# A change to a kernel

A Trainium2 kernel in raw Bass. Each change is traced through the code before it is run; then its result is given, and at the end why.

## The inputs

From the reference program:

~~~python
D_MODEL = 1024
BATCH = 1
SEQ = 256
DEPTH = 1
DEC_BATCH = 8
DEC_SEQ = 1
PAST_LEN = 2048
PAGE_SIZE = 128
MLA_HEADS = 8
Q_LORA = 256
KV_LORA = 128
QK_NOPE = 128
QK_ROPE = 64
V_HEAD = 128
ROPE_THETA = 10000.0
ATTN_SCALE = (QK_NOPE + QK_ROPE) ** -0.5
Q_BLOCK = 128
GLA_HEADS = 4
GLA_DK = 128
GLA_DV = 256
GLA_RANK = 16
GLA_TAU = 16.0
GLA_CHUNK = 64
N_MEM = 256
MEM_HEADS = 4
MEM_HEAD_DIM = 128
N_EXPERTS = 32
TOP_K = 4
D_FF = 1024
SWIGLU_LIMIT = 7.0
SWIGLU_ALPHA = 1.702
EPS = 1e-6
MLA_V_WIDTH = MLA_HEADS * V_HEAD
GLA_K_WIDTH = GLA_HEADS * GLA_DK
GLA_V_WIDTH = GLA_HEADS * GLA_DV
MEM_WIDTH = MEM_HEADS * MEM_HEAD_DIM
IN_SPLITS = (Q_LORA, KV_LORA, QK_ROPE, GLA_K_WIDTH, GLA_K_WIDTH, GLA_V_WIDTH, GLA_V_WIDTH, GLA_RANK, D_MODEL, D_MODEL)
D_IN = Q_LORA + KV_LORA + QK_ROPE + 2 * GLA_K_WIDTH + 2 * GLA_V_WIDTH + GLA_RANK + 2 * D_MODEL
kernel_name = "hybrid_mla_gla_moe_decode_step"
~~~

The reference program's inputs, by name, type and shape:

~~~text
x_prompt: float32 [1, 256, 1024]
x_sample: float32 [8, 1, 1024]
cache_kv_latent: float32 [1, 160, 128, 128]
cache_k_rope: float32 [1, 160, 128, 64]
state_gla: float32 [1, 8, 4, 128, 256]
cache_mem_k: float32 [1, 8, 256, 4, 128]
cache_mem_v: float32 [1, 8, 256, 4, 128]
page_table: int32 [8, 16]
mem_prompt: float32 [1, 256, 1024]
g_attn: float32 [1, 1024]
w_in: float32 [1, 1024, 5584]
g_q: float32 [1, 256]
g_kv: float32 [1, 128]
w_uq: float32 [1, 256, 1536]
w_uk: float32 [1, 128, 8, 128]
w_uv: float32 [1, 128, 8, 128]
w_a2: float32 [1, 16, 512]
b_a: float32 [1, 512]
g_gla: float32 [1, 256]
w_o_mla: float32 [1, 1024, 1024]
w_o_gla: float32 [1, 1024, 1024]
w_out: float32 [1, 1024, 1024]
g_mem: float32 [1, 1024]
w_mk: float32 [1, 1024, 512]
w_mv: float32 [1, 1024, 512]
g_cross: float32 [1, 1024]
w_mq: float32 [1, 1024, 512]
w_mo: float32 [1, 512, 1024]
g_ffn: float32 [1, 1024]
w_router: float32 [1, 1024, 32]
b_router: float32 [1, 32]
w_gate_up: float32 [1, 32, 1024, 2048]
b_gate_up: float32 [1, 32, 2048]
w_down: float32 [1, 32, 1024, 1024]
b_down: float32 [1, 32, 1024]
g_final: float32 [1024]
~~~

## The kernel

This version passes the check below. Parts that the changes do not touch are left out, as marked.

~~~python
from contextlib import ExitStack
import numpy as np
import concourse.bass as bass
from concourse import mybir
ALU = mybir.AluOpType
ACT = mybir.ActivationFunctionType
F32 = mybir.dt.float32
I32 = mybir.dt.int32
U32 = mybir.dt.uint32
AX = mybir.AxisListType.X
P = 128
D = 1024
KC = D // P
PROMPT, SAMPLE = 256, 8
T = PROMPT + SAMPLE
TILES = [(0, 128), (128, 128), (256, 8)]
H_MLA, NOPE, ROPE, LORA = 8, 128, 64, 128
H_GLA, DK, DV, CH = 4, 128, 256, 64
NCH = PROMPT // CH
H_MEM, NMEM = 4, 256
NE, TOPK, DFF = 32, 4, 1024
CAP = 64
SEATS = CAP - SAMPLE
# ... lines 24 to 26 left out
ATTN_SCALE = float((NOPE + ROPE) ** -0.5)
MEM_SCALE = float(P ** -0.5)
# ... lines 29 to 34 left out
GAINS = {"g_attn": 0, "g_mem": 8, "g_cross": 16, "g_ffn": 24, "g_final": 32, "g_q": 40, "g_kv": 42, "g_gla": 43, "b_a": 45}
N_GAINS = 49
CONSTS = {}
for _name, _n in [("ident", 128), ("ones", 128), ("count", 64), ("seat", 1), ("before", 128), ("rot", 128), ("cos", T), ("sin", T),
                  ("carry", PROMPT), ("causal", 384), ("upto", 64), ("spread", 128),
                  ("within", 2), ("pick", 8 * 32)]:
    CONSTS[_name] = (sum(n for _, n in CONSTS.values()), _n)
N_CONST = sum(n for _, n in CONSTS.values())
# ... lines 43 to 48 left out
def constants():
# ... lines 50 to 65 left out
    pos = np.concatenate([np.arange(PROMPT), np.full(SAMPLE, PAST)]).astype(f)
# ... lines 67 to 70 left out
    put("count", np.tile(np.concatenate([np.arange(SEATS), OWN_SEAT + np.arange(SAMPLE)]).astype(f), (P, 1)))
# ... lines 72 to 98 left out
LI = {n: i for i, n in enumerate(LIN)}
NORM_CHUNKS = {3: 2, 4: 1, 1: 1}
BY_CHUNK = ()
TURN = (["gains0", "gains1", "uk0", "uk1"] + [f"m{c}" for c in range(8)]
# ... lines 103 to 105 left out
        + [f"xk{b}_{g}" for b in range(8) for g in range(2)] + ["xp0", "xp1", "xst", "xp2", "xp3"]
        + ["cwt"])
TI = {n: i for i, n in enumerate(TURN)}
RING = [("in_a", "kr"), ("uq", "qr3"), ("mk", "mk3"), ("mv", "mv1"), ("gv0", "gv3"), ("gq", "gq3"), ("gk", "gk3"), ("gv1", "gv7"),
        ("uv", "uv7"), ("gg0", "gg3"), ("gg1", "gg7"), ("zm0", "zm3"), ("zm1", "zm7"), ("zg0", "zg3"), ("zg1", "zg7"),
        ("om0", "om3"), ("om1", "om7"), ("og0", "og3"), ("og1", "og7"), ("wo0", "wo3"), ("wo1", "wo7"), ("mq", "mq3"), ("mo", "mo7")]
RI = {n: i for i, (n, _) in enumerate(RING)}
# ... lines 113 to 120 stand in the diff
def build(nc, ins, outs, consts, gains):
    (x_prompt, x_sample, cache_lat, cache_rope, state_gla, mem_k_in, mem_v_in, page_table, mem_prompt, w_in,
     w_uq, w_uk, w_uv, w_a2, w_o_mla, w_o_gla, w_out, w_mk, w_mv, w_mq, w_mo,
     w_router, b_router, w_gate_up, b_gate_up, w_down, b_down) = ins
    (y_prompt, y_sample, o_lat_p, o_rope_p, o_state_p, o_memk_p, o_memv_p, o_lat_s, o_rope_s, o_state_s) = outs
    ctx = ExitStack()
    with ctx:
        sems = {}
        def S(name):
            if name not in sems:
                sems[name] = ctx.enter_context(nc.semaphore("s_" + name))
            return sems[name]
        def sb(name, n, dt=F32, p=P):
            return ctx.enter_context(nc.sbuf_tensor(name, [p, n], dt))
        B = [ctx.enter_context(nc.psum_tensor(f"bank{i}", [P, 512], F32)) for i in range(8)]
        TURN_BANKS, SCORE_BANK = [B[5], B[6]], B[7]
        SCORE_BANKS = [B[7], B[4]]
# ... lines 138 to 150 left out
        def slot(n):
            if n < RING_SLOTS:
                return ring[:, n * SLOT:(n + 1) * SLOT]
            o = {6: MOE_END, 7: 0, 8: MOE_END + SLOT, 9: MOE_END + 2 * SLOT}[n]
            return A[:, o:o + SLOT]
        def view(o, n, b=None):
            v = A[:, o:o + n]
            return v if b is None else v.rearrange("p (a b) -> p a b", b=b)
        X = ring[:, 4 * SLOT:6 * SLOT]
        def xview(o, n, b=None):
            v = X[:, o:o + n]
            return v if b is None else v.rearrange("p (a b) -> p a b", b=b)
# ... lines 163 to 174 left out
        rstd = small(T, T)
        past_max = small(4, 2)
        past_bias, past_sum, past_own, past_inv = (small(2) for _ in range(4))
# ... lines 178 to 183 left out
        def both_halves(keys, at, j, rows, c, block):
            v = keys[j][rows, 32 * c:32 * c + 32]
            return bass.AP(v.tensor, v.offset, [list(v.ap[0]), [at[j + 4] - at[j], 2], [block, 8], [1, 32]])
# ... lines 187 to 193 left out
        past = slot(3).rearrange("p (g n) -> p g n", g=2)
        q_blocks = past[:, 1, :].rearrange("p (g n) -> p g n", g=2)[:, :, 0:768].rearrange("p g (c j k) -> p g c j k", c=6, j=4)
        PAST_BANKS = [B[4], B[5], B[6], B[7]]
# ... lines 197 to 200 left out
        def lin_bank(name):
            return B[LI[name] % 4]
        def turn_bank(name):
            return B[7] if name == "cwt" else TURN_BANKS[TI[name] % 2]
# ... lines 205 to 217 left out
        def w_ready(eng, name):
            n = RI[name]
            eng.wait_ge(S(f"slot{RING_SLOT[n]}_loaded"), 16 * (len(before_in_slot(n)) + 1))
        x_tok = xview(0, 3072, D)
        m_tok = xview(3072, 2048, D)
# ... lines 223 to 225 left out
        X_BANK = [B[i] for i in (0, 1, 2, 3, 7, 4, 5, 6)]
# ... lines 227 to 235 left out
        QUERY_BLOCKS = [(1, slice(0, 256)), (0, slice(256, 384))]
# ... lines 237 to 245 left out
        v_tok = xview(0, 2048, D)
# ... lines 247 to 249 left out
        k_rows = slot(3)[0:64, 0:2048].rearrange("p (b n) -> p b n", b=SAMPLE)
        def row_parts(name):
# ... lines 252 to 254 left out
            if name == "ks":
                return [(ks_tok[32 * g:32 * g + SAMPLE, :], SAMPLE, (256 * g, 256 * g + 256)) for g in range(2)]
# ... lines 257 to 260 left out
            return [(vs_tok[32 * g:32 * g + SAMPLE, :], SAMPLE, (0, 512))]
        o_tok = view(12608, 2048, D)
# ... lines 263 to 276 left out
        hn_tok = view(4160, 3072, D)
# ... lines 278 to 284 left out
        hT = moe_buf(512, P)
        sel = moe_buf(3 * 2 * CAP, 2 * CAP)
        wsel = moe_buf(3 * 2 * CAP, 2 * CAP)
        pick_b = moe_buf(2 * CAP, CAP)
# ... lines 289 to 297 left out
        y_rows = moe_buf(1024)
# ... lines 299 to 303 left out
        weights = gate[:, 108:204].rearrange("p (t e) -> p t e", e=NE)
        top8 = up[:, 108:132].rearrange("p (t k) -> p t k", k=8)
        top_sum = up[:, 132:138]
        y_tok = view(4160, 3072, D)
        g_rows, y_junk, y_mean = slot(8)[:, 0:D], slot(9)[:, 0:3072].rearrange("p (i n) -> p i n", n=512), slot(8)[:, D:D + 16]
        Y_BANK = [[B[0], B[1]], [B[2], B[5]], [B[6], B[7]]]
        ROWS = [(tt, g) for g in range(2) for tt in range(3)]
        def row_bank(i):
            return B[5 + i % 3]
        def hn_part(i):
            tt, g = ROWS[i]
            n = TILES[tt][1]
# ... lines 316 to 320 left out
        def _(sp):
            def into(n, nk, cols):
                return slot(n)[:, 0:nk * cols].rearrange("p (c n) -> p c n", c=nk)
# ... lines 324 to 328 left out
            for half in range(2):
                for name, w, at in (("gv", w_in, C_GV), ("gg", w_in, C_GG), ("zm", w_in, C_ZM), ("zg", w_in, C_ZG),
                                    ("om", w_o_mla, 0), ("og", w_o_gla, 0), ("wo", w_out, 0)):
                    trunk[f"{name}{half}"] = (w_cols(w, at + 512 * half, 512), 8, 512)
            sp.dma_start(C[:], consts[:, 0:KEPT]).then_inc(S("units_loaded"), 16)
            sp.dma_start(gain_rows[0:N_GAINS, :], gains).then_inc(S("gains_loaded"), 16)
            for tt, (t0, n) in enumerate(TILES):
                src = x_prompt[0, t0:t0 + n, :] if tt < 2 else x_sample[:, 0, :]
                sp.dma_start(x_tok[0:n, tt, :], src).then_inc(S("x_loaded"), 16)
            for n, (name, _) in enumerate(RING):
                if name == "zm0":
                    sp.wait_ge(S("kv_sample"), 8)
                elif before_in_slot(n):
                    lin_full(sp, RING[before_in_slot(n)[-1]][1])
                src, nk, cols = trunk[name]
                sp.dma_start(into(RING_SLOT[n], nk, cols), src).then_inc(S(f"slot{RING_SLOT[n]}_loaded"), 16)
                if name == "in_a":
                    sp.dma_start(m_tok, mem_prompt[0].rearrange("(t p) d -> p t d", p=P)).then_inc(S("mem_loaded"), 16)
                    sp.dma_start(table, consts[:, KEPT:]).then_inc(S("const_loaded"), 16)
                    sp.dma_start(wuk, w_uk[0].rearrange("r h n -> r (h n)")).then_inc(S("uk_loaded"), 16)
            def load_expert(n, rows, used=None):
                if used is not None:
                    sp.wait_ge(S(f"slot{n}_used"), used)
                sp.dma_start(slot(n).rearrange("p (c n) -> p c n", n=rows.shape[-1]), rows).then_inc(S(f"slot{n}_loaded"), 16)
# ... lines 353 to 356 left out
            def down_of(e, h):
                if isinstance(e, int):
                    return w_down[0, e].rearrange("(h p c) n -> p h c n", p=P, h=2)[:, h]
                return w_down[0, bass.ds(e, 1)].rearrange("o (h p c) n -> p (o h) c n", p=P, h=2)[:, h]
            def load_gate_up(e, odd, used, first=0, last=4):
                for j in range(first, last):
                    load_expert(GATE_UP_SLOT[j][odd], gate_up_of(e, j), used)
            def load_down(e, used):
                for h in range(2):
                    load_expert(DOWN_SLOT[h], down_of(e, h), used)
            def loads_of_pass(p):
                load_gate_up(2, 0, p * (NE // 2 + 1) + 1)
                load_gate_up(3, 1, p * (NE // 2) + 1)
                load_down(1, p * N_DOWN + 1)
                with sp.Fori(1, NE // 4) as q:
                    load_gate_up(2 * q + 2, 0, p * (NE // 2 + 1) + q + 1, 0, 3)
                    load_down(2 * q, p * N_DOWN + 2 * q)
                    load_gate_up(2 * q + 2, 0, p * (NE // 2 + 1) + q + 1, 3, 4)
# ... lines 375 to 388 stand in the diff
            lin_full(sp, last_reader[1])
            load_expert(1, gate_up_of(0, 1))
            lin_full(sp, last_reader[2])
            load_expert(2, gate_up_of(0, 2))
            lin_full(sp, "xs")
            load_expert(6, gate_up_of(0, 3))
            lin_full(sp, "xpv1")
            load_expert(4, gate_up_of(1, 0))
            load_expert(5, gate_up_of(1, 1))
            lin_full(sp, last_reader[0])
            load_expert(0, gate_up_of(1, 2))
            sp.wait_ge(S("square_sums"), 5)
            sp.wait_ge(S("stored"), 16 * 7)
            load_expert(7, gate_up_of(1, 3))
            lin_full(sp, "lg")
            sp.wait_ge(S("rows_turned"), 6)
            for h in range(2):
                load_expert(DOWN_SLOT[h], down_of(0, h))
            loads_of_pass(0)
            sp.wait_ge(S("npass"), 1)
            npass = sp.value_load(whole[0:1, 0:1], min_val=1, max_val=MAX_PASS)
            with sp.If(npass > 1):
                with sp.Fori(1, npass) as p:
                    load_gate_up(0, 0, p * (NE // 2 + 1))
                    load_gate_up(1, 1, p * (NE // 2))
                    load_down(0, p * N_DOWN)
                    loads_of_pass(p)
            sp.wait_ge(S(f"slot{DOWN_SLOT[0]}_used"), npass * N_DOWN)
            r = GAINS["g_final"]
            sp.dma_start(g_rows, gains[r:r + KC, :].rearrange("(o c) p -> o (c p)", o=1).to_broadcast([P, D])).then_inc(S("g_rows"), 16)
# ... lines 419 to 424 stand in the diff
        def _(pool):
            pool.dma_start(pages[0:16, 0:8].bitcast(I32), page_table.rearrange("b j -> j b"), allow_slow_non_contiguous=True)\
                .then_inc(S("pages_loaded"), 16)
            pool.wait_ge(S("x_loaded"), 48)
# ... lines 429 to 445 left out
            for n in range(16):
# ... lines 447 to 449 left out
                if n == 7:
                    turned(pool, "ckvt")
                    turned(pool, "krt")
                    for tt, (t0, m) in enumerate(TILES):
# ... lines 454 to 491 left out
            pool.wait_ge(S("y_rows"), 4)
            pool.dma_start(y_rows[0:32, :], b_down[0]).then_inc(S("b_down"), 16)
# ... lines 494 to 499 left out
        def _(pe):
# ... lines 501 to 506 left out
            def lin(name, parts, width, m=P):
                open_bank(name)
                for j, (l, r) in enumerate(parts):
                    mm = nc.tensor.matmul(lin_bank(name)[0:m, 0:width], l, r, start=(j == 0), stop=(j == len(parts) - 1))
                mm.then_inc(S("product_full"), 1)
            def turn(name, parts):
# ... lines 513 to 517 left out
                for at, src in parts:
                    k, m = src.shape[0], src.shape[-1]
                    r = src.base_partition()
                    mm = nc.tensor.transpose(turn_bank(name)[0:m, at:at + k], src, ident[r:r + k, r:r + k])
                mm.then_inc(S("turn_full"), 1)
            def norm(k, src, nchunk, width, groups=1):
                pe.wait_ge(S("squares"), squares_before(k) + 1)
                for g in range(groups):
                    for c in range(nchunk):
                        mm = nc.tensor.matmul(B[4 + g][:, 0:width], ones, src[:, (g * nchunk + c) * width:(g * nchunk + c + 1) * width],
                                              start=(c == 0), stop=(c == nchunk - 1))
                mm.then_inc(S("square_sums"), 1)
            def norm_chunk(k, c, width=T):
                pe.wait_ge(S("squares"), squares_before(k) + c + 1)
                mm = nc.tensor.matmul(B[4][:, 0:width], ones, squares[:, c * width:(c + 1) * width], start=(c == 0), stop=(c == KC - 1))
                if c == KC - 1:
                    mm.then_inc(S("square_sums"), 1)
            def w(name, nk, cols):
                return slot(RING_SLOT[RI[name]])[:, 0:nk * cols].rearrange("p (c n) -> p c n", c=nk)
            def project(names, ring_name, nk, cols, rhs, width=T, m=P, first=0):
                w_ready(pe, ring_name)
                for j, name in enumerate(names):
# ... lines 540 to 550 left out
            for c in range(KC):
                if c >= 6:
                    turned(pe, f"gains{c - 6}")
                for tt, (t0, n) in enumerate(TILES):
# ... lines 555 to 571 left out
            pe.wait_ge(S("rstd"), 1)
# ... lines 573 to 647 left out
            def early(*numbers):
                for n in numbers:
                    if n < len(EARLY):
                        group, at = [("gv0", 0), ("gq", 4), ("gk", 8), ("gv1", 12)][n // 4]
# ... lines 652 to 696 left out
            def pair_scores(k):
# ... lines 698 to 705 left out
                for qb, cols in QUERY_BLOCKS:
                    for odd in range(2):
                        half = slice(ROPE * odd, ROPE * odd + ROPE)
# ... lines 709 to 819 left out
            for tt in range(2):
                for pair in range(2):
                    name = f"go{2 * tt + pair}"
                    open_bank(name)
                    for h in (2 * pair, 2 * pair + 1):
                        at = DV * (h % 2)
# ... lines 826 to 851 left out
            for c in range(KC):
                project([f"wo{c}"], f"wo{c // 4}", 8, 512, mla_out, first=128 * (c % 4))
                pe.wait_ge(S(f"memory{c}"), 16)
                for g in range(2):
                    turn(f"xk{c}_{g}", [(NMEM * i + P * t, Kx[:, c, t, P * (2 * g + i):P * (2 * g + i) + P]) for i in range(2) for t in range(2)])
# ... lines 857 to 939 left out
            def turn_row_tile(i):
                tt, g = ROWS[i]
                t0, n = TILES[tt]
# ... lines 943 to 947 left out
            def keep_clock(n):
                for _ in range(n):
                    nc.tensor.transpose(B[3][:, 0:P], ident, ident)
# ... lines 951 to 956 left out
            for tt, (t0, n) in enumerate(TILES):
                mm = nc.tensor.matmul(B[4][0:n, tt:tt + 1], squares[:, t0:t0 + n], ones[:, 0:1], start=True, stop=True)
# ... lines 959 to 961 left out
            for tt, (t0, n) in enumerate(TILES):
# ... lines 963 to 971 left out
            nc.tensor.matmul(ranks[:, 0:2 * NE], con("before"), take_wide[:, NE:3 * NE], start=False, stop=False)
            nc.tensor.matmul(ranks[:, 2 * NE:3 * NE], ones, take[:, 0, :], start=False, stop=True).then_inc(S("product_full"), 1)
            lin_done(pe, "lt2")
            def gather(half, tiles=2):
                for k in range(4):
                    a = P * (k + 4 * half)
                    for tt, (_, n) in enumerate(TILES[:tiles]):
                        mm = nc.tensor.matmul(B[2 + 3 * half][:, P * k:P * k + P], hn_tok[0:n, tt, a:a + P], sel[0:n, tt, :], start=(tt == 0), stop=(tt == tiles - 1))
                mm.then_inc(S("gathered"), 1)
            def trunk_loads(n):
                return RING_SLOT.count(n)
            def gate_up_rows(first, last, e, p, q):
                for k in range(first, last):
                    n = GATE_UP_SLOT[k // 2][e]
                    if k % 2 == 0:
                        pe.wait_ge(S(f"slot{n}_loaded"), 16 * (p * (NE // 2 + 1 - e) + q + 1 + trunk_loads(n)))
                    for i in range(4):
                        a = 2 * DFF * (k % 2) + 512 * i
                        mm = nc.tensor.matmul(B[i // 2][CAP * (i % 2):CAP * (i % 2) + CAP, :], xg[:, k, CAP * e:CAP * e + CAP],
                                              slot(n)[:, a:a + 512], start=False, stop=(k == KC - 1))
                    if k % 2:
                        mm.then_inc(S(f"slot{n}_used"), 1)
            def bias_rows(e):
                for q in range(4):
                    nc.tensor.matmul(B[q // 2][CAP * (q % 2):CAP * (q % 2) + CAP, :], pick_b[32 * q:32 * q + 32, e, :], b_gu[32 * q:32 * q + 32, :],
                                     start=True, stop=False)
            def turn_hidden(n):
                pe.wait_ge(S("hidden"), n + 1)
# ... lines 1000 to 1019 stand in the diff
                for c in range(first, last):
                    if c >= 3:
                        pe.wait_ge(S("added"), 8 * m + c - 2)
                    nc.tensor.matmul(B[5 + c % 3][:, 0:T], y_rows[:, 128 * c:128 * c + 128], wselT, start=True, stop=True)\
# ... lines 1024 to 1027 left out
            def expert_pair(q, p, first, last=False):
# ... lines 1029 to 1035 left out
                gate_up_rows(0, 4, 0, p, q)
                if not first:
                    turn_hidden(n - 1)
                gate_up_rows(4, KC, 0, p, q)
                if first and isinstance(m, int):
                    pe.wait_ge(S("routed"), 1)
                    turn("cwt", [(t0, cw[0:n, tt, 0:32]) for tt, (t0, n) in enumerate(TILES)])
                if not first:
                    down_rows(n - 1, p, 2 * q - 1)
                banks_clipped(n + 1)
                bias_rows(1)
                gate_up_rows(0, 4, 1, p, q)
                turn_hidden(n)
# ... lines 1049 to 1055 stand in the diff
                    gather(0)
                pe.wait_ge(S("added"), 8 * m + 8)
                if not last:
                    gather(1)
                pe.wait_ge(S("weighted"), m + 1)
# ... lines 1061 to 1067 stand in the diff
            bias_rows(0)
            keep_clock(3)
            pe.wait_ge(S("rows_copied"), 6)
            lin_done(pe, "rk")
            pe.wait_ge(S("selected"), 1)
            gather(0, 3)
            gather(1, 3)
            def rows_of_residual(p):
                banks_clipped(p * NE + NE)
                pe.wait_ge(S("weights_copied"), p * (NE // 2) + (NE // 2 + 1))
                for c in range(KC):
                    for tt, (t0, n) in enumerate(TILES):
                        a = P * (c % 4)
                        nc.tensor.matmul(Y_BANK[tt][c // 4][0:n, a:a + P], h_T[:, c, t0:t0 + n], ident, start=(c % 4 == 0), stop=False,
                                         is_transpose=True)
            def add_to_rows(done):
                for tt, (t0, n) in enumerate(TILES):
                    for g in range(2):
                        mm = nc.tensor.matmul(Y_BANK[tt][g][0:n, :], wselT[:, t0:t0 + n], y_rows[:, 512 * g:512 * g + 512], start=False, stop=True)
                        if done:
                            mm.then_inc(S(done), 1)
            def experts(p):
                expert_pair(0, p, True)
                with pe.Fori(1, NE // 2 - 1) as q:
                    expert_pair(q, p, False)
# ... lines 1093 to 1099 stand in the diff
                with pe.Fori(1, npass) as p:
                    pe.wait_ge(S("y_rows"), p * (2 * NE) + 4)
                    pe.wait_ge(S("weights_copied"), p * (NE // 2) + 1)
                    add_to_rows(None)
                    pe.wait_ge(S("selected"), p * (NE // 2) + 1)
# ... lines 1105 to 1108 left out
            pe.wait_ge(S("y_rows"), npass * (2 * NE) + 4)
            pe.wait_ge(S("weights_copied"), npass * (NE // 2) + 1)
            add_to_rows("sum_rows")
            assert order == [len(LIN), len(TURN)]
        @block.scalar
        def _(act):
# ... lines 1115 to 1120 left out
            def out(name, dst, func=ACT.Copy, m=P, width=T, src=None, **kw):
# ... lines 1122 to 1124 left out
                nc.scalar.activation(dst, lin_bank(name)[0:m, 0:width] if src is None else src, func, **kw).then_inc(S("product_out"), 1)
            def gain(c, n, name):
                act.wait_ge(S("resid_added"), KC * n + c + 1)
                nc.scalar.activation(n_T[:, c, :], h_T[:, c, :], ACT.Copy, scale=gT[:, GAINS[name] + c:GAINS[name] + c + 1]).then_inc(S("gained"), 1)
# ... lines 1129 to 1134 left out
            def root(k, dst):
                act.wait_ge(S("inverse"), k)
                nc.scalar.activation(dst, dst, ACT.Sqrt).then_inc(S("rstd"), 1)
            turn_out("gains1", [(gT[:, 32:N_GAINS], P, (0, N_GAINS - 32))])
            turned(act, "gains0")
            for c in range(KC):
                act.wait_ge(S("x_turned"), c + 1)
                nc.scalar.activation(n_T[:, c, :], X_BANK[c][:, 0:T], ACT.Copy, scale=gT[:, GAINS["g_attn"] + c:GAINS["g_attn"] + c + 1])\
                    .then_inc(S("x_gained"), 1)
            def square_rows(i, src, n):
                nc.scalar.activation(square_junk[i][0:n, :], src, ACT.Square, scale=float(D ** -0.5), accum_out=row_sums[0:n, i:i + 1])\
                    .then_inc(S("token_sums"), 1)
            def root_of_rows(k, parts):
                act.wait_ge(S("inverse"), k)
                for cols, n in parts:
                    ins = nc.scalar.activation(row_sums[0:n, cols], row_sums[0:n, cols], ACT.Sqrt)
                ins.then_inc(S("rstd"), 1)
            act.wait_ge(S("x_loaded"), 48)
            for tt, (_, n) in enumerate(TILES):
                square_rows(tt, x_tok[0:n, tt, :], n)
            root_of_rows(1, [(slice(0, 2), P), (slice(2, 3), SAMPLE)])
# ... lines 1156 to 1158 left out
            root_of_rows(2, [(slice(3, 5), P)])
            turn_out("uk1", [(ukT[:, 512:1024], P, (0, 512))])
            for c in range(1, KC, 2):
                act.wait_ge(S("turn_full"), TI[f"m{c}"] + 1)
                nc.scalar.activation(memT[:, c, :], turn_bank(f"m{c}")[:, 0:NMEM], ACT.Copy, scale=gT[:, GAINS["g_mem"] + c:GAINS["g_mem"] + c + 1])\
# ... lines 1164 to 1166 left out
            root(3, rstd)
            out("mk0", memk[:, 0, :], width=NMEM)
            for h in range(H_MLA):
                out(f"qn{h}", big2[:, h, :])
                if h == 5:
                    root(4, rstd)
# ... lines 1173 to 1186 left out
            def past_exp(g):
                act.wait_ge(S("past_bias"), g + 1)
                nc.scalar.activation(past_own[:, g:g + 1], past_max[:, g, 1:2], ACT.Exp, bias=past_bias[:, g:g + 1], scale=ATTN_SCALE)
                nc.scalar.activation(past[:, g, :], past[:, g, :], ACT.Exp, bias=past_bias[:, g:g + 1], scale=ATTN_SCALE,
                                     accum_out=past_sum[:, g:g + 1]).then_inc(S("past_exp"), 1)
            def probs_out(g):
                for c in range(4):
                    if TI[f"P{g}_{c}"] % 2:
                        turn_out(f"P{g}_{c}", [(past[:, g, 512 * c:512 * c + 512], P, (0, 512))])
# ... lines 1196 to 1207 left out
            def early(*numbers):
                for n in numbers:
                    if n < len(EARLY):
                        group, c = EARLY[n][:2], int(EARLY[n][2])
                        dst = {"gv": gvT, "gq": gqT, "gk": gkT}[group]
                        out(EARLY[n], dst[:, c, :], scale=float(DK ** -0.5) if group == "gq" else 1.0)
# ... lines 1214 to 1221 left out
            def decay_step(u):
# ... lines 1223 to 1225 left out
                if u == 1:
                    link(nc.scalar.activation(gb, gb, ACT.Exp, scale=-1.0))
                if u == 2:
                    nc.scalar.activation(gb, gb, ACT.Ln, bias=1.0).then_inc(S("softplus"), 1)
                if u == 6:
                    act.wait_ge(S("cumulated"), 4)
                    nc.scalar.activation(ge[:, :, 0:PROMPT], gb[:, :, 0:PROMPT], ACT.Exp, scale=1.0 / 16)
                if u == 7:
                    nc.scalar.activation(ge[:, :, PROMPT:T], gla[:, :, PROMPT:T], ACT.Exp, scale=1.0 / 16).then_inc(S("decays"), 1)
                if u == 8:
                    act.wait_ge(S("to_chunk_end"), 4)
                    nc.scalar.activation(gtmp[:, :, 0:PROMPT], gtmp[:, :, 0:PROMPT], ACT.Exp, scale=1.0 / 16)
                if u == 9:
                    nc.scalar.activation(gb[:, :, 0:PROMPT], gb[:, :, 0:PROMPT], ACT.Exp, scale=-1.0 / 16).then_inc(S("k_factors"), 1)
# ... lines 1240 to 1243 left out
            def unit_exp(h):
                act.wait_ge(S("shifted"), h + 1)
                for qb, cols in QUERY_BLOCKS:
                    u = 2 * h + qb
                    ins = nc.scalar.activation(att[h % 2][:, cols], att[h % 2][:, cols], ACT.Exp, bias=nmx[:, u:u + 1],
                                               accum_out=nmx[:, 16 + u:17 + u])
# ... lines 1250 to 1279 left out
            nc.scalar.activation(gla_junk[:, 0:DV], SCORE_BANK[:, 0:DV], ACT.Square, accum_out=gla_sum[:, 8:9]).then_inc(S("o_sample_squared"), 1)
# ... lines 1281 to 1287 left out
            nc.scalar.activation(o_smp, SCORE_BANK[:, 0:DV], ACT.Copy, scale=gla_scale[:, 8:9]).then_inc(S("o_sample"), 1)
            for n in range(8):
                h, odd = n // 2, n % 2
                if n == 6:
                    out("gg6", silu_gg[:, 6, :], ACT.Silu)
                if odd == 0:
                    act.wait_ge(S(f"state_out{h}"), 32)
                out(f"kv{n}", states[:, h, odd:4:2, :], src=lin_bank(f"kv{n}")[:].rearrange("p (c v) -> p c v", c=2))
# ... lines 1296 to 1299 left out
            for n in range(4):
                tt, pair = n // 2, n % 2
                lin_full(act, f"go{n}")
                for j in range(2):
                    i = 2 * n + j
                    nc.scalar.activation(gla_junk[:, DV * i:DV * i + DV], lin_bank(f"go{n}")[:, DV * j:DV * j + DV], ACT.Square,
                                         accum_out=gla_sum[:, i:i + 1]).then_inc(S("gla_squared"), 1)
# ... lines 1307 to 1309 left out
            for c in range(KC):
                out(f"zm{c}", sig_zm[:, c, :], ACT.Sigmoid)
                if c == 3:
                    for h in range(H_GLA):
                        if TI[f"gt{h}"] % 2:
                            act.wait_ge(S("turn_full"), TI[f"gt{h}"] + 1)
                            for j in range(2):
                                ins = nc.scalar.activation(gla_out[:, 2 * h + j, 0:PROMPT], turn_bank(f"gt{h}")[:, DV * j:DV * j + DV], ACT.Copy,
                                                           scale=gT[:, GAINS["g_gla"] + j:GAINS["g_gla"] + j + 1])
# ... lines 1319 to 1326 left out
            for c in range(KC):
# ... lines 1328 to 1330 left out
                for g in range(2):
                    if TI[f"xk{c}_{g}"] % 2:
                        turn_out(f"xk{c}_{g}", [(KxT[c].rearrange("p a b -> p (a b)")[:, 512 * g:512 * g + 512], P, (0, 512))])
# ... lines 1334 to 1337 left out
            def memory_exp(h):
                act.wait_ge(S("x_shifted"), h + 1)
                for qb in range(2):
                    ins = nc.scalar.activation(xatt[h % 2][:, qb, :], SCORE_BANKS[h % 2][:, NMEM * qb:NMEM * qb + NMEM], ACT.Exp,
                                               bias=xshift[:, 2 * h + qb:2 * h + qb + 1], accum_out=xsum[:, 2 * h + qb:2 * h + qb + 1])
# ... lines 1343 to 1351 left out
            out("xs", xs, ACT.Exp, width=NMEM, bias=xshift[:, 8:9], accum_out=xsum[:, 8:9])
# ... lines 1353 to 1361 left out
            for g in range(2):
                out(f"xpv{g}", xov[g], width=512, scale=xinv[:, 8:9])
# ... lines 1364 to 1369 left out
            def row_tile_out(i):
# ... lines 1371 to 1373 left out
                nc.scalar.activation(dst, src, ACT.Copy, scale=rstd_tok[0:TILES[tt][1], tt:tt + 1]).then_inc(S("rows_copied"), 1)
# ... lines 1375 to 1381 left out
            nc.scalar.activation(rstd_tok[0:SAMPLE, 2:3], rstd_tok[0:SAMPLE, 2:3], ACT.Sqrt).then_inc(S("rstd"), 1)
            act.wait_ge(S("rstd"), 6)
# ... lines 1384 to 1387 left out
            nc.scalar.activation(weights, weights, ACT.Exp).then_inc(S("top_exp"), 1)
# ... lines 1389 to 1391 left out
            def gathered(g):
                places = CAP if isinstance(g, int) and g == 0 else SEATS
                for half in range(2):
                    act.wait_ge(S("gathered"), 2 * g + half + 1)
                    nc.scalar.copy(xg[:, 4 * half:4 * half + 4, :].rearrange("p k (e c) -> p k e c", e=2)[:, :, :, 0:places],
                                   B[2 + 3 * half][:].rearrange("p (k e c) -> p k e c", k=4, e=2)[:, :, :, 0:places]).then_inc(S("x_pair"), 1)
            def hidden_out(n):
                act.wait_ge(S("hidden_turned"), n + 1)
                nc.scalar.copy(hT.rearrange("p a b -> p (a b)"), B[3][:]).then_inc(S("hT"), 1)
            def sigmoid(n):
                act.wait_ge(S("gate"), n + 1)
# ... lines 1403 to 1409 stand in the diff
                    nc.scalar.copy(y_rows[CAP * odd:CAP * odd + CAP, 512 * half:512 * half + 512], B[4][CAP * half:CAP * half + CAP, :])\
                        .then_inc(S("y_rows"), 1)
            def expert_pair(q, p, first, last=False):
                m = p * (NE // 2) + q
                n = 2 * m
# ... lines 1415 to 1421 left out
                if not last:
                    gathered(m + 1)
                act.wait_ge(S("weights_turned"), m + 1)
                nc.scalar.copy(wselT, B[6][:, 0:T]).then_inc(S("weights_copied"), 1)
                down_out(p, 2 * q, 0)
            def experts(p):
                gathered(p * (NE // 2))
                expert_pair(0, p, True)
                with act.Fori(1, NE // 2 - 1) as q:
# ... lines 1431 to 1434 left out
            experts(0)
            act.wait_ge(S("npass"), 1)
            npass = act.value_load(whole[0:1, 0:1], min_val=1, max_val=MAX_PASS)
            with act.If(npass > 1):
# ... lines 1439 to 1453 stand in the diff
            V = nc.vector
            steps = [0]
            def link(ins):
                steps[0] += 1
# ... lines 1458 to 1469 left out
            def scale_by_rms(k, src, dst, gain, nchunk, width, dim, rs, groups=1):
                dve.wait_ge(S("square_sums"), k - 1)
                for g in range(groups):
                    ins = V.tensor_scalar(rs[:, g, 0:width], B[4 + g][:, 0:width], 1.0 / dim, EPS, ALU.mult, ALU.add)
                link(ins)
                V.reciprocal(rs[:, :, 0:width], rs[:, :, 0:width]).then_inc(S("inverse"), 1)
                dve.wait_ge(S("rstd"), k)
# ... lines 1477 to 1483 left out
            def inverse_of_squares(k, dim, rs):
                dve.wait_ge(S("square_sums"), k - 1)
                link(V.tensor_scalar(rs, B[4][:, 0:T], 1.0 / dim, EPS, ALU.mult, ALU.add))
                V.reciprocal(rs, rs).then_inc(S("inverse"), 1)
                dve.wait_ge(S("rstd"), k)
# ... lines 1489 to 1514 left out
            inverse_of_rows_at_start(3, [(slice(0, 2), P), (slice(2, 3), SAMPLE)])
            dve.wait_ge(S("square_sums"), 1)
            link(V.tensor_copy(rstd2[:, 0, :], B[4][:, 0:T]))
# ... lines 1518 to 1522 left out
            inverse_of_rows_at_start(5, [(slice(3, 5), P)])
            dve.wait_ge(S("rstd"), 2)
# ... lines 1525 to 1536 left out
            scale_by_rms(3, cq, cq, "g_q", 2, T, 256, rstd)
# ... lines 1538 to 1542 left out
            scale_by_rms(4, ckvT[:, None, :], ckvT[:, None, :], "g_kv", 1, T, LORA, rstd)
# ... lines 1544 to 1566 left out
            for odd in range(2):
                half = slice(64 * odd, 64 * odd + 64)
                V.tensor_tensor(own_rope[half, :, odd:8:2], q_pairs[half, :, PROMPT:T].rearrange("p j b -> p b j"),
                                bc(krT[half, PROMPT:T, None], [64, 8, 4]), ALU.mult).then_inc(S("q_sample"), 1)
            lin_done(dve, "mk1")
            lin_full(dve, "qb")
            for g in range(2):
                V.tensor_copy(q_blocks[:, g, 0:4, :, 0:8], lin_bank("qb")[:, 0:256].rearrange("p (c h b) -> p c b h", c=4, b=8)[:, :, 4 * g:4 * g + 4, :])
                for odd in range(2):
                    ins = V.tensor_copy(q_blocks[:, g, 4:6, :, odd:8:2],
                                        lin_bank("qb")[:, 256 + 64 * odd:320 + 64 * odd].rearrange("p (c j b) -> p c b j", c=2, b=8)[:, :, 4 * g:4 * g + 4, :])
# ... lines 1578 to 1587 left out
            def probs_out(g):
                for c in range(4):
                    if TI[f"P{g}_{c}"] % 2 == 0:
                        turn_out(f"P{g}_{c}", [(past[:, g, 512 * c:512 * c + 512], P, (0, 512))])
# ... lines 1592 to 1773 left out
            def keys_turned(c):
                for g in range(2):
                    if TI[f"xk{c}_{g}"] % 2 == 0:
                        turn_out(f"xk{c}_{g}", [(flat(KxT[c])[:, 512 * g:512 * g + 512], P, (0, 512))])
            add_to_residual(evacuated("wo", big2), keys_turned)
            V.memset(xq_wide, 0.0).then_inc(S("x_wide"), 1)
            inverse_of_squares(5, D, rstd2[:, 0, :])
# ... lines 1781 to 1826 left out
            V.memset(y_rows, 0.0).then_inc(S("y_rows"), 4)
# ... lines 1828 to 1835 left out
            V.tensor_scalar(rstd_tok[:, 0:2], B[4][:, 0:2], 1.0 / D, EPS, ALU.mult, ALU.add)
            link(V.tensor_scalar(rstd_tok[0:SAMPLE, 2:3], B[4][0:SAMPLE, 2:3], 1.0 / D, EPS, ALU.mult, ALU.add))
            V.reciprocal(rstd_tok[:, 0:2], rstd_tok[:, 0:2])
            V.reciprocal(rstd_tok[0:SAMPLE, 2:3], rstd_tok[0:SAMPLE, 2:3]).then_inc(S("inverse"), 1)
            dve.wait_ge(S("rstd"), 6)
            for tt, (_, n) in enumerate(TILES):
# ... lines 1842 to 1848 left out
            for tt, (_, n) in enumerate(TILES):
# ... lines 1850 to 1853 left out
            V.tensor_tensor(weights, logits[:, :, PADS:], bc(top8[:, :, 0:1], [P, 3, NE]), ALU.subtract).then_inc(S("top_shifted"), 1)
            by_place = [P, 3, 2, CAP]
            def one_hots(ranks):
                V.tensor_tensor(sel.rearrange("p t (e c) -> p t e c", e=2), bc(con("count")[:, None, None, 0:CAP], by_place),
# ... lines 1858 to 1861 left out
            def pick_bias(eye):
                V.tensor_copy(pick_b, bc(eye.rearrange("p (e o) -> p e o", o=1), [P, 2, CAP])).then_inc(S("bias_picked"), 1)
# ... lines 1864 to 1871 left out
            link(V.tensor_tensor(weights, weights, take, ALU.mult))
            link(V.tensor_reduce(top_sum[:, 0:3], weights, AX, ALU.add))
            link(V.tensor_scalar(top_sum[:, 0:3], top_sum[:, 0:3], 0.5, None, ALU.max))
            link(V.reciprocal(top_sum[:, 3:6], top_sum[:, 0:3]))
            V.tensor_tensor(cw[:, :, 0:NE], weights, bc(top_sum[:, 3:6, None], [P, 3, NE]), ALU.mult).then_inc(S("routed"), 1)
# ... lines 1877 to 1881 left out
            link(V.tensor_scalar(cnts[0:1, 33:34], cnts[0:1, 32:33], float(SEATS), 1.0, ALU.is_gt, ALU.add))
            for j in range(2, MAX_PASS):
                link(V.scalar_tensor_tensor(out=cnts[0:1, 32 + j:33 + j], in0=cnts[0:1, 32:33], scalar=float(SEATS * j), in1=cnts[0:1, 31 + j:32 + j],
                                            op0=ALU.is_gt, op1=ALU.add))
            V.tensor_copy(whole[0:1, 0:1], cnts[0:1, 31 + MAX_PASS:32 + MAX_PASS]).then_inc(S("npass"), 1)
            def add_scattered(m, first, last):
                for c in range(first, last):
                    dve.wait_ge(S("scattered"), 8 * m + c + 1)
                    V.tensor_tensor(h_T[:, c, :], h_T[:, c, :], B[5 + c % 3][:, 0:T], ALU.add).then_inc(S("added"), 1)
            def hidden(n, p, q, odd):
                dve.wait_ge(S(f"slot{GATE_UP_SLOT[3][odd]}_used"), p * (NE // 2 + 1 - odd) + q + 1)
                V.tensor_scalar(gate, B[0][:], 7.0, None, ALU.min).then_inc(S("gate"), 1)
                V.tensor_scalar(up, B[1][:], 7.0, -7.0, ALU.min, ALU.max).then_inc(S("up_clipped"), 1)
# ... lines 1895 to 1900 left out
            def expert_pair(q, p, first, last=False):
# ... lines 1902 to 1911 left out
                if not last:
# ... lines 1913 to 1916 left out
                add_scattered(m, 0, KC)
                hidden(2 * m + 1, p, q, 1)
                pick_bias(cureye[:, 2:4])
            def experts(p):
                expert_pair(0, p, True)
# ... lines 1922 to 1928 stand in the diff
            npass = dve.value_load(whole[0:1, 0:1], min_val=1, max_val=MAX_PASS)
            with dve.If(npass > 1):
                with dve.Fori(1, npass) as p:
                    V.tensor_scalar(posm, posm, float(-SEATS), None, ALU.add).then_inc(S("next_ranks"), 1)
                    dve.wait_ge(S("next_ranks"), p)
                    dve.wait_ge(S("gathered"), p * NE)
                    one_hots(posm[:, :, 0:2])
                    pick_bias(eyes[:, 0:2])
                    experts(p)
            def inverse_of_rows(tt, n):
                dve.wait_ge(S("sum_squared"), 2 * tt + 2)
                m = y_mean[0:n, 6 + tt:7 + tt]
# ... lines 1941 to 1959 stand in the diff
_OUTS = [(1, 256, 1024), (8, 1, 1024), (1, 1, 256, 128), (1, 1, 256, 64), (1, 1, 4, 128, 256), (1, 1, 256, 4, 128), (1, 1, 256, 4, 128),
         (1, 8, 1, 128), (1, 8, 1, 64), (1, 8, 4, 128, 256)]
def kernel(**inputs):
    import concourse.bacc as _bacc
    from concourse.bass_utils import run_bass_kernel_spmd as _run
# ... lines 1965 to 1976 left out
    outs = [nc.dram_tensor(f"out_{i}", shape, F32, kind="ExternalOutput").ap() for i, shape in enumerate(_OUTS)]
# ... lines 1978 to 1980 left out
~~~

## The check

Each version is built for the chip and then run in the instruction-level simulator with its race detector on. The run must end, and the outputs must be finite and agree with the reference within bounds. A version can fail by a data race, a semaphore race, a deadlock, NaN or inf, wrong values, a read of memory that it has not written, or a refusal by the build. The simulator fills memory that was never written with NaN and refuses most reads of bytes that still belong to an earlier tile.

## Change 1, to the kernel above

~~~diff
--- before.py
+++ after.py
@@ -113,8 +113,8 @@
 RING_SLOT = [0, 3, 1, 2, 0, 1, 2, 0, 1, 2, 0, 3, 1, 2, 0, 3, 1, 2, 0, 3, 1, 2, 0]
 GATE_UP_SLOT = ((3, 4), (1, 5), (2, 0), (6, 7))
 DOWN_SLOT = (8, 9)
-LAST_DOWN_SLOT = ((3, 1), (2, 6))
-N_DOWN = NE - 2
+LAST_DOWN_SLOT = (3, 1, 2, 6)
+N_DOWN = NE - 1
 PADS, LOW = 8 - TOPK, -3.0e38
 def before_in_slot(n):
     return [i for i in range(n) if RING_SLOT[i] == RING_SLOT[n]]
@@ -375,14 +375,23 @@
                     load_gate_up(2 * q + 3, 1, p * (NE // 2) + q + 1, 0, 3)
                     load_down(2 * q + 1, p * N_DOWN + 2 * q + 1)
                     load_gate_up(2 * q + 3, 1, p * (NE // 2) + q + 1, 3, 4)
-                with sp.Fori(NE // 4, NE // 2 - 1) as q:
+                with sp.Fori(NE // 4, NE // 2 - 2) as q:
                     load_down(2 * q, p * N_DOWN + 2 * q)
                     load_gate_up(2 * q + 2, 0, p * (NE // 2 + 1) + q + 1)
                     load_down(2 * q + 1, p * N_DOWN + 2 * q + 1)
                     load_gate_up(2 * q + 3, 1, p * (NE // 2) + q + 1)
-                for e in (NE - 2, NE - 1):
-                    for h in range(2):
-                        load_expert(LAST_DOWN_SLOT[e % 2][h], down_of(e, h), p * (NE // 2 + 1) + NE // 2)
+                q = NE // 2 - 2
+                load_down(2 * q, p * N_DOWN + 2 * q)
+                load_gate_up(2 * q + 2, 0, p * (NE // 2 + 1) + q + 1)
+                load_down(2 * q + 1, p * N_DOWN + 2 * q + 1)
+                load_gate_up(2 * q + 3, 1, p * (NE // 2) + q + 1, 0, 3)
+                load_expert(DOWN_SLOT[0], down_of(NE - 2, 0), p * N_DOWN + NE - 2)
+                load_gate_up(2 * q + 3, 1, p * (NE // 2) + q + 1, 3, 4)
+                load_expert(DOWN_SLOT[1], down_of(NE - 2, 1), p * N_DOWN + NE - 2)
+                for i, n in enumerate(LAST_DOWN_SLOT):
+                    sp.wait_ge(S(f"slot{n}_used"), p * (NE // 2 + 1) + NE // 2)
+                    sp.dma_start(slot(n)[:, 0:2 * D].rearrange("p (c n) -> p c n", n=D), down_of(NE - 1, i // 2)[:, 2 * (i % 2):2 * (i % 2) + 2, :])\
+                        .then_inc(S(f"slot{n}_loaded"), 16)
             last_reader = {RING_SLOT[n]: reader for n, (_, reader) in enumerate(RING)}
             lin_full(sp, last_reader[3])
             load_expert(3, gate_up_of(0, 0))
@@ -419,6 +428,8 @@
             for tt, (t0, n) in enumerate(TILES):
                 dst = y_prompt[0, t0:t0 + n, :] if tt < 2 else y_sample[:, 0, :]
                 sp.wait_ge(S("y_rows_out"), tt + 1)
+                if tt == 2:
+                    sp.wait_ge(S("rstd"), 10)
                 sp.dma_start(dst, y_tok[0:n, tt, :]).then_inc(S("y_stored"), 16)
             sp.wait_ge(S("y_stored"), 48)
         @block.gpsimd
@@ -1000,20 +1011,31 @@
                 for i in range(4):
                     mm = nc.tensor.transpose(B[3][:, 128 * i:128 * i + 128], up.rearrange("p (a c) -> p c a", c=4)[:, i, :], ident)
                 mm.then_inc(S("hidden_turned"), 1)
-            def down_rows(n, p, e, at=None):
+            def down_product(k, weights):
+                for half in range(2):
+                    mm = nc.tensor.matmul(B[4][CAP * half:CAP * half + CAP, :], hT[:, k % 4, CAP * (k // 4):CAP * (k // 4) + CAP],
+                                          weights[:, 512 * half:512 * half + 512], start=(k == 0), stop=(k == KC - 1))
+                return mm
+            def down_half(h, n, p, e):
+                if h == 0:
+                    pe.wait_ge(S("hT"), n + 1)
+                    pe.wait_ge(S("y_rows"), 2 * n + 4)
+                j = DOWN_SLOT[h]
+                pe.wait_ge(S(f"slot{j}_loaded"), 16 * (p * N_DOWN + e + 1))
+                for c in range(4):
+                    mm = down_product(4 * h + c, slot(j)[:, D * c:D * c + D])
+                mm.then_inc(S(f"slot{j}_used"), 1)
+            def down_rows(n, p, e):
+                down_half(0, n, p, e)
+                down_half(1, n, p, e)
+            def last_down_rows(n, p):
                 pe.wait_ge(S("hT"), n + 1)
                 pe.wait_ge(S("y_rows"), 2 * n + 4)
-                for k in range(KC):
-                    h, c = k // 4, k % 4
-                    j = DOWN_SLOT[h] if at is None else at[h]
-                    if c == 0:
-                        pe.wait_ge(S(f"slot{j}_loaded"), 16 * (p * N_DOWN + e + 1 if at is None else (p + 1) * (NE // 2 + 1) + trunk_loads(j)))
-                    for half in range(2):
-                        a = D * c + 512 * half
-                        mm = nc.tensor.matmul(B[4][CAP * half:CAP * half + CAP, :], hT[:, c, CAP * (k // 4):CAP * (k // 4) + CAP],
-                                              slot(j)[:, a:a + 512], start=(k == 0), stop=(k == KC - 1))
-                    if c == 3:
-                        mm.then_inc(S(f"slot{j}_used"), 1)
+                for i, j in enumerate(LAST_DOWN_SLOT):
+                    pe.wait_ge(S(f"slot{j}_loaded"), 16 * ((p + 1) * (NE // 2 + 1) + trunk_loads(j)))
+                    for c in range(2):
+                        mm = down_product(2 * i + c, slot(j)[:, D * c:D * c + D])
+                    mm.then_inc(S(f"slot{j}_used"), 1)
             def scatter(m, first, last):
                 pe.wait_ge(S("y_rows"), 4 * m + 4)
                 pe.wait_ge(S("weights_copied"), m + 1)
@@ -1049,7 +1071,7 @@
                 if first:
                     turned(pe, "cwt")
                 scatter(m, 0, 5)
-                gate_up_rows(4, KC, 1, p, q)
+                gate_up_rows(4, 6 if last else KC, 1, p, q)
                 scatter(m, 5, KC)
                 if not last:
                     pe.wait_ge(S("selected"), m + 2)
@@ -1061,7 +1083,10 @@
                 for tt, (t0, k) in enumerate(TILES):
                     mm = nc.tensor.transpose(B[6][:, t0:t0 + k], wsel[0:k, tt, :], ident[0:k, 0:k])
                 mm.then_inc(S("weights_turned"), 1)
-                down_rows(n, p, 2 * q, LAST_DOWN_SLOT[0] if last else None)
+                down_half(0, n, p, 2 * q)
+                if last:
+                    gate_up_rows(6, KC, 1, p, q)
+                down_half(1, n, p, 2 * q)
             pe.wait_ge(S("b_gate_up"), 64)
             pe.wait_ge(S("b_down"), 16)
             pe.wait_ge(S("bias_picked"), 1)
@@ -1093,7 +1118,7 @@
                 expert_pair(NE // 2 - 1, p, False, True)
                 turn_hidden(p * NE + (NE - 1))
                 rows_of_residual(p)
-                down_rows(p * NE + (NE - 1), p, NE - 1, LAST_DOWN_SLOT[1])
+                last_down_rows(p * NE + (NE - 1), p)
             experts(0)
             npass = pe.value_load(whole[0:1, 0:1], min_val=1, max_val=MAX_PASS)
             with pe.If(npass > 1):
@@ -1403,7 +1428,7 @@
                 nc.scalar.activation(sg, gate, ACT.Sigmoid, scale=1.702).then_inc(S("sigmoid"), 1)
             def down_out(p, e, odd):
                 if isinstance(e, int) and e >= N_DOWN:
-                    act.wait_ge(S(f"slot{LAST_DOWN_SLOT[odd][1]}_used"), (p + 1) * (NE // 2 + 1))
+                    act.wait_ge(S(f"slot{LAST_DOWN_SLOT[-1]}_used"), (p + 1) * (NE // 2 + 1))
                 else:
                     act.wait_ge(S(f"slot{DOWN_SLOT[1]}_used"), p * N_DOWN + e + 1)
                 for half in range(1 if isinstance(e, int) and e == NE - 1 else 2):
@@ -1439,15 +1464,26 @@
                 with act.Fori(1, npass) as p:
                     experts(p)
             nc.scalar.activation(y_mean[:, 15:16], rstd_tok[:, 0:1], ACT.Sqrt)
-            for tt, (_, n) in enumerate(TILES):
-                for g in range(2):
-                    i = 2 * tt + g
-                    act.wait_ge(S("sum_rows"), i + 1)
-                    nc.scalar.activation(y_junk[0:n, i, :], Y_BANK[tt][g][0:n, :], ACT.Square, scale=float(D ** -0.5),
-                                         accum_out=y_mean[0:n, i:i + 1]).then_inc(S("sum_squared"), 1)
-            for tt, (_, n) in enumerate(TILES):
+            def squares_of_rows(tt, g):
+                i, n = 2 * tt + g, TILES[tt][1]
+                act.wait_ge(S("sum_rows"), i + 1)
+                nc.scalar.activation(y_junk[0:n, i, :], Y_BANK[tt][g][0:n, :], ACT.Square, scale=float(D ** -0.5),
+                                     accum_out=y_mean[0:n, i:i + 1]).then_inc(S("sum_squared"), 1)
+            def root_of_rows(tt):
+                n = TILES[tt][1]
                 act.wait_ge(S("inverse"), 7 + tt)
                 nc.scalar.activation(y_mean[0:n, 6 + tt:7 + tt], y_mean[0:n, 6 + tt:7 + tt], ACT.Sqrt).then_inc(S("rstd"), 1)
+            squares_of_rows(0, 0)
+            squares_of_rows(0, 1)
+            squares_of_rows(1, 0)
+            root_of_rows(0)
+            squares_of_rows(1, 1)
+            squares_of_rows(2, 0)
+            squares_of_rows(2, 1)
+            root_of_rows(1)
+            root_of_rows(2)
+            act.wait_ge(S("rstd"), 9)
+            nc.scalar.activation(y_tok[0:SAMPLE, 2, 0:512], y_tok[0:SAMPLE, 2, 0:512], ACT.Copy, scale=y_mean[0:SAMPLE, 8:9]).then_inc(S("rstd"), 1)
             assert order[0] == len(LIN)
         @block.vector
         def _(dve):
@@ -1922,7 +1958,7 @@
                 with dve.Fori(1, NE // 2 - 1) as q:
                     expert_pair(q, p, False)
                 expert_pair(NE // 2 - 1, p, False, True)
-                dve.wait_ge(S(f"slot{LAST_DOWN_SLOT[1][1]}_used"), (p + 1) * (NE // 2 + 1))
+                dve.wait_ge(S(f"slot{LAST_DOWN_SLOT[-1]}_used"), (p + 1) * (NE // 2 + 1))
                 V.tensor_copy(y_rows[CAP:2 * CAP, 512:1024], B[4][CAP:2 * CAP, :]).then_inc(S("y_rows"), 1)
             experts(0)
             dve.wait_ge(S("npass"), 1)
@@ -1941,19 +1977,22 @@
                 link(V.scalar_tensor_tensor(out=m, in0=y_mean[0:n, 2 * tt:2 * tt + 1], scalar=EPS, in1=y_mean[0:n, 2 * tt + 1:2 * tt + 2],
                                             op0=ALU.add, op1=ALU.add))
                 V.reciprocal(m, m).then_inc(S("inverse"), 1)
-            def rows_of_result(tt, n):
+            def rows_of_result(tt, n, halves):
                 dve.wait_ge(S("rstd"), 7 + tt)
-                for g in range(2):
+                for g in halves:
                     a = slice(512 * g, 512 * g + 512)
                     ins = V.scalar_tensor_tensor(out=y_tok[0:n, tt, a], in0=Y_BANK[tt][g][0:n, :], scalar=y_mean[0:n, 6 + tt:7 + tt],
                                                  in1=g_rows[0:n, a], op0=ALU.mult, op1=ALU.mult)
                 ins.then_inc(S("y_rows_out"), 1)
             dve.wait_ge(S("g_rows"), 16)
-            for tt, (_, n) in enumerate(TILES):
-                inverse_of_rows(tt, n)
-                if tt:
-                    rows_of_result(tt - 1, TILES[tt - 1][1])
-            rows_of_result(2, SAMPLE)
+            inverse_of_rows(0, P)
+            rows_of_result(0, P, (0, 1))
+            inverse_of_rows(1, P)
+            dve.wait_ge(S("sum_squared"), 5)
+            V.tensor_tensor(y_tok[0:SAMPLE, 2, 0:512], Y_BANK[2][0][0:SAMPLE, :], g_rows[0:SAMPLE, 0:512], ALU.mult)
+            inverse_of_rows(2, SAMPLE)
+            rows_of_result(1, P, (0, 1))
+            rows_of_result(2, SAMPLE, (1,))
 _INS = ["x_prompt", "x_sample", "cache_kv_latent", "cache_k_rope", "state_gla", "cache_mem_k", "cache_mem_v", "page_table", "mem_prompt",
         "g_attn", "w_in", "g_q", "g_kv", "w_uq", "w_uk", "w_uv", "w_a2", "b_a", "g_gla", "w_o_mla", "w_o_gla", "w_out", "g_mem", "w_mk",
         "w_mv", "g_cross", "w_mq", "w_mo", "g_ffn", "w_router", "b_router", "w_gate_up", "b_gate_up", "w_down", "b_down", "g_final"]
~~~

### Trace

1. The diff in order.
 - Constants: `LAST_DOWN_SLOT` becomes flat (3, 1, 2, 6), and `N_DOWN` goes from 30 to 31.
 - SP: the last loop stops at q=13, q=14 is written out, expert 30's down halves go to slots 8 and 9, and expert 31's go as quarters to slots 3, 1, 2, 6.
 - SP tail: sample rows also wait for `rstd` 10.
 - PE: `down_product`, `down_half`, `last_down_rows` on B[4]; the last pair puts `gate_up_rows(6, KC, 1)` between expert 30's down halves.
 - ACT: `down_out` threshold; tail squares and roots are reordered, and one new in-place scaling of `y_tok[0:SAMPLE, 2, 0:512]` is added.
 - DVE: index of the last-slot wait; a new `tensor_tensor` from B[6]; a `halves` argument.

2. Down counts per pass. Slots 8 and 9 now serve experts 0..30, which is 31 uses each, equal to `N_DOWN`. Expert 0 in pass p waits used >= 31p. Expert 1 waits 31p+1, and `load_down(2*q, ...)` at q=7 (expert 14) waits 31p+14. At q=14, expert 28 waits 28 and expert 29 waits 29; expert 30 waits `p * N_DOWN + NE - 2` = 31p+30. PE waits 16*(31p+e+1), so expert 30 needs 16*31 at p=0. Loads and uses match in later passes too.

3. Even gate-up slots 3, 1, 2, 6. Sixteen even experts plus one quarter give 17 = NE//2+1 uses and loads. The quarters wait `p * (NE // 2 + 1) + NE // 2` = 17p+16, when expert 30 has read that slot. PE waits 16*((p+1)*17 + trunk_loads(j)), the 17th load of the pass. The next pass's `load_gate_up(0, 0, p * (NE // 2 + 1))` waits for 17 per finished pass. Odd slots 4, 5, 0, 7 keep 16; expert 31's loads wait 16p+15. Loops q=1..7, q=8..13 and the written q=14 cover experts 4..31 once.

4. Do the quarters hold the rows the products expect? `down_of(NE-1, i // 2)` has dims p, 4, 1024, and takes c = 2(i%2) and 2(i%2)+1. The destination is 2048 columns, two rows of 1024. PE uses k=2i+c: i=0 gives k=0,1; i=1 gives 2,3; i=2 gives 4,5 from half 1; i=3 gives 6,7. `hT[:, k % 4, CAP * (k // 4):...]` selects the same chunk and half. For `down_half`, k=4h+c reads slot row c, the same formula as the removed loop. Start is k=0 and stop is k=7 in both. Shapes are [128,64] by [128,512] into 64 partitions by 512 columns, one bank.

5. Can the split of the last pair deadlock? PE issues gate-up 0..5 of expert 31, scatter, the `weighted` wait, transposes, `down_half(0)`, then slot 7's rows, then `down_half(1)`. DVE's `hidden(2m+1)` waits for slot 7's use, now later. DVE issues `add_scattered(m, 0, KC)` before it, and only `pick_bias` after it. The line that raises `weighted` is left out; what is printed leaves no increment of it behind `hidden(2m+1)`. `down_half(0)` needs hT 31 and `y_rows` 2*30+4=64, which come from experts 30 and 29, neither needing slot 7's new use. SP queues down 30 half 0, slot 7, down 30 half 1 in PE's reading order, and each waits only for earlier uses. The quarters come after all of these and need expert 30's gate-up, already issued.

6. Does the interleaving spoil accumulation? Expert 30's down group is open in B[4] while gate-up accumulates in B[0] and B[1]. The Trainium skill's PSUM page ties a clear by the first matmul to its own bank and quadrants, so different banks keep their partial sums. `gate_up_rows(6, KC, 1)` issues no start. DVE reads B[0] and B[1] only after k=7's increment. DVE may read these while PE writes B[4], different banks.

7. Is hT overwritten early? `turn_hidden(31)` is issued after `down_half(1)`, and ACT copies into hT only after `hidden_turned` 32. The TensorE page says matmuls complete in program order, so the old hT has been read. B[3] is free because `down_half(0)` waited for hT 31. Expert 31 waits `y_rows` 66: 4 initial plus 2*31, so ACT has emptied B[4].

8. Readers of B[4]. For expert 30, `e >= N_DOWN` is false, so ACT waits slot 9 at 31p+31, raised by the final product. For expert 31, ACT and DVE wait slot 6 at 17(p+1), raised at i=3. They then read partitions 0..63 and 64..127 respectively, different quadrants.

9. Tail reuse of slots 8 and 9. SP writes `g_rows` into slot 8 after used reaches 31*npass, the end of expert 30's half 0. ACT's `y_mean` write follows `down_out` of expert 31, past every reader. `y_junk` in slot 9 follows `sum_rows`, also past expert 30's half 1.

10. Tail waits. DVE: inverse 7 after sum_squared 2; result 0 after rstd 7; inverse 8 after sum_squared 4; product after 5; inverse 9 after 6. ACT: three squares, root 0 (needs inverse 7, obtainable at sum_squared 2), squares four to six, root 1, root 2. None is circular. `root_of_rows` is redefined, but its calls with the old signature are executed earlier in the function.

11. New accesses. The fifth square is (2, 0), so ACT has left B[6] before DVE's `tensor_tensor` reads it; the sixth is on B[7]. The operands are one PSUM and one SBUF tensor, legal. Does ACT's scaling see the product? That instruction has no increment, but DVE's linked addition and the reciprocal raising `inverse` to 9 follow it on the strict FIFO. ACT waits for inverse 9 in root 2 before the scaling. The ScalarE read of column 8 is guarded by its own `rstd` 9 wait. DVE writes columns 512..1023 and ACT 0..511, so they are disjoint.

12. Output. Columns 0..511 become Y*g, then times rstd, the same product as before. Only ACT raises `rstd`; the scaling makes it 10. SP waits `y_rows_out` 3 for the right half and `rstd` 10 for the left before storing. Rows 0 and 1 keep their former waits.

13. Forecast: no fault follows from the printed lines. The riskiest new access is ACT's in-place scaling of DVE's unsignalled product, closed by `act.wait_ge(S("inverse"), 7 + tt)` at tt=2, whose increment is behind the product on DVE. The remaining doubt is in the left-out lines of the expert pair on ACT and DVE. The version should pass.

Verdict before the run: it passes the check (chance of passing: 87 in 100).

### Result

The version passed the check. It also gave the right result on a Trainium2 chip.

## Why change 1 passed

A near version failed with a data race:

~~~text
PsumBankConflict: PSUM bank conflict (core 0): DVE READ(bank6) and the earlier Activation READ(bank6) both use PSUM bank 6, partitions 0-31, and nothing orders them: the earlier instruction is Activation instruction #475 and engine DVE is only synchronized with Activation instructions through #474.
Prior Instruction I-5389 : ACT Activation wait:S[s_sum_rows]>=5 out=[dt.float32@arena_set+23592:[[25640, 8], [1, 512]], dt.float32@arena_set+18476:[[25640, 8], [1, 1]]] in=[dt.float32@bank6_set:[[512, 8], [1, 512]], 0, 0.03125, 0] func=ActivationFunctionType.Square  update:S[s_sum_squared]++1
[cut]
~~~

From that version to this one (the hunks that bear on the fault; one other is left out):

~~~diff
--- before.py
+++ after.py
@@ -1485,5 +1484,5 @@
             root_of_rows(2)
             act.wait_ge(S("rstd"), 9)
-            nc.scalar.activation(y_tok[0:SAMPLE, 2, :], y_tok[0:SAMPLE, 2, :], ACT.Copy, scale=y_mean[0:SAMPLE, 8:9]).then_inc(S("rstd"), 1)
+            nc.scalar.activation(y_tok[0:SAMPLE, 2, 0:512], y_tok[0:SAMPLE, 2, 0:512], ACT.Copy, scale=y_mean[0:SAMPLE, 8:9]).then_inc(S("rstd"), 1)
             assert order[0] == len(LIN)
         @block.vector
@@ -1979,7 +1978,7 @@
                                             op0=ALU.add, op1=ALU.add))
                 V.reciprocal(m, m).then_inc(S("inverse"), 1)
-            def rows_of_result(tt, n):
+            def rows_of_result(tt, n, halves):
                 dve.wait_ge(S("rstd"), 7 + tt)
-                for g in range(2):
+                for g in halves:
                     a = slice(512 * g, 512 * g + 512)
                     ins = V.scalar_tensor_tensor(out=y_tok[0:n, tt, a], in0=Y_BANK[tt][g][0:n, :], scalar=y_mean[0:n, 6 + tt:7 + tt],
@@ -1988,12 +1987,11 @@
             dve.wait_ge(S("g_rows"), 16)
             inverse_of_rows(0, P)
-            rows_of_result(0, P)
+            rows_of_result(0, P, (0, 1))
             inverse_of_rows(1, P)
-            for g in range(2):
-                a = slice(512 * g, 512 * g + 512)
-                dve.wait_ge(S("sum_rows"), 5 + g)
-                V.tensor_tensor(y_tok[0:SAMPLE, 2, a], Y_BANK[2][g][0:SAMPLE, :], g_rows[0:SAMPLE, a], ALU.mult)
+            dve.wait_ge(S("sum_squared"), 5)
+            V.tensor_tensor(y_tok[0:SAMPLE, 2, 0:512], Y_BANK[2][0][0:SAMPLE, :], g_rows[0:SAMPLE, 0:512], ALU.mult)
             inverse_of_rows(2, SAMPLE)
-            rows_of_result(1, P)
+            rows_of_result(1, P, (0, 1))
+            rows_of_result(2, SAMPLE, (1,))
 _INS = ["x_prompt", "x_sample", "cache_kv_latent", "cache_k_rope", "state_gla", "cache_mem_k", "cache_mem_v", "page_table", "mem_prompt",
         "g_attn", "w_in", "g_q", "g_kv", "w_uq", "w_uk", "w_uv", "w_a2", "b_a", "g_gla", "w_o_mla", "w_o_gla", "w_out", "g_mem", "w_mk",
~~~

The likeliest break was the new early product on DVE, which reads `Y_BANK[2][0]`, B[6], while ACT squares the same bank. `dve.wait_ge(S("sum_squared"), 5)` closes it: the fifth increment belongs to `squares_of_rows(2, 0)`, so ACT has finished reading B[6].

The near version waited for `sum_rows` 5 + g instead. PE raises that semaphore, and ACT's square waits for the same value, so it released both readers at once. The message names ACT #475, waiting `s_sum_rows` >= 5 and reading bank6, with DVE synchronized only through #474. That fits the earlier `sum_squared` 4 wait in `inverse_of_rows(1, P)`. The DVE reader is likely the g = 0 `tensor_tensor`.

The rule is in the message and in the Trainium skill's page on PSUM: two engines on one bank and quadrant must be ordered, read against read included.

The other half, B[7], now goes through `rows_of_result(2, SAMPLE, (1,))`. Its `rstd` 9 wait follows ACT's sixth square. ACT's in-place scaling accordingly covers only columns 0:512. In the kernel before the change, `rows_of_result(2, SAMPLE)` had both halves behind that `rstd` 9 wait.

The trace in hindsight. The forecast was right. Step 11 decided it: the fifth square is (2, 0), so B[6] is free before DVE's product. The B[7] read is covered only in part: step 11 puts the sixth square there, step 10 orders root 2 after it, but the `rstd` 9 wait before DVE's read is not spelled out. Steps 5 and 11 rested on left-out lines: where `weighted` is raised, and what `link` does. Step 13 called the unsignalled product before ACT's scaling the riskiest access; the near run points instead to the B[6] read. The pass settles the doubt about the left-out lines of the expert pair for the simulated run.

To carry over. When a read of a PSUM bank is moved earlier and another engine also reads that bank, check that the wait of whichever reader comes later counts the other reader's completion, and not only the producer's semaphore that releases both.
